# A change to a kernel

A Trainium2 kernel in raw Bass. Each change is traced through the code before it is run; then its result is given, and at the end why.

## The inputs

From the reference program:

~~~python
D_MODEL = 1024
BATCH = 1
SEQ = 1024
DEPTH = 1
DEC_BATCH = 8
DEC_SEQ = 4
PAST_LEN = 1024
PAGE_SIZE = 128
N_HEADS = 8
HEAD_DIM = 64
N_KV_HEADS = 2
GROUP = N_HEADS // N_KV_HEADS
NSA_WIDTH = N_HEADS * HEAD_DIM
KV_WIDTH = N_KV_HEADS * HEAD_DIM
CMP_LEN = 32
CMP_STRIDE = 16
CMP_HIDDEN = 128
SLC_BLK = 64
TOP_N = 16
WINDOW = 512
Q_BLOCK = 128
ROPE_THETA = 10000.0
ATTN_SCALE = HEAD_DIM ** -0.5
FORCE_BONUS = 1e4
NEG_INF = -1e30
GMLP_WIDTH = 512
GMLP_GROUPS = 8
GMLP_GROUP_DIM = GMLP_WIDTH // GMLP_GROUPS
GMLP_CHUNK = 128
N_MEM = 256
CROSS_HEADS = 4
CROSS_HEAD_DIM = D_MODEL // CROSS_HEADS
CROSS_SCALE = CROSS_HEAD_DIM ** -0.5
D_FF = -(-8 * D_MODEL // (3 * 256)) * 256
NORM_EPS = 1e-6
IN_SIZES = (NSA_WIDTH, KV_WIDTH, KV_WIDTH, KV_WIDTH, KV_WIDTH, KV_WIDTH, KV_WIDTH, N_HEADS * 3,
            GMLP_WIDTH, GMLP_WIDTH, D_MODEL, D_MODEL)
IN_WIDTH = sum(IN_SIZES)
IN_SPLITS = tuple(sum(IN_SIZES[:i + 1]) for i in range(len(IN_SIZES) - 1))
~~~

The reference program's inputs, by name, type and shape:

~~~text
x_prompt: float32 [1, 1024, 1024]
x_sample: float32 [8, 4, 1024]
mem_prompt: float32 [1, 256, 1024]
cache_cmp_k: float32 [1, 80, 128, 2, 64]
cache_cmp_v: float32 [1, 80, 128, 2, 64]
cache_slc_k: float32 [1, 80, 128, 2, 64]
cache_slc_v: float32 [1, 80, 128, 2, 64]
page_table: int32 [8, 8]
state_win_k: float32 [1, 8, 512, 2, 64]
state_win_v: float32 [1, 8, 512, 2, 64]
cache_mem_k: float32 [1, 8, 256, 4, 256]
cache_mem_v: float32 [1, 8, 256, 4, 256]
g_mix: float32 [1, 1024]
w_in: float32 [1, 1024, 4376]
cmp_pe: float32 [1, 2, 32, 64]
cmp_w1: float32 [1, 2, 32, 64, 128]
cmp_w2: float32 [1, 2, 128, 64]
gmlp_ln_g: float32 [1, 512]
gmlp_ln_b: float32 [1, 512]
gmlp_ws: float32 [1, 8, 128, 128]
gmlp_bs: float32 [1, 8, 128]
w_branch_a: float32 [1, 512, 1024]
w_branch_b: float32 [1, 512, 1024]
w_out: float32 [1, 1024, 1024]
g_cross: float32 [1, 1024]
g_mem: float32 [1, 1024]
w_cq: float32 [1, 1024, 1024]
w_ck: float32 [1, 1024, 1024]
w_cv: float32 [1, 1024, 1024]
w_co: float32 [1, 1024, 1024]
g_ffn: float32 [1, 1024]
w_gate: float32 [1, 1024, 2816]
w_up: float32 [1, 1024, 2816]
w_down: float32 [1, 2816, 1024]
g_final: float32 [1024]
~~~

## The kernel

This version passes the check below. Parts that the changes do not touch are left out, as marked.

~~~python
from contextlib import ExitStack
import numpy as np
import concourse.bass as bass
from concourse import mybir
# ... lines 5 to 10 stand in the diff
D = 1024
KD = D // P
NP = 1024
NB = 8
NS = 4
TS = NB * NS
T = NP + TS
NT = NP // P
CH = 3
C = T // CH
HD = 64
G = 4
CMP = 63
SRC = NB + 1
PAIRS = 512
PAGES = 8
N_POOL = 80
WIN = 512
NM = 256
FF = 2816
KF = FF // P
EPS = 1e-6
NEG = -1e30
# ... lines 34 to 87 left out
class Chain:
    def __init__(self, eng, sem):
        self.eng, self.sem, self.n = eng, sem, 0
    def __call__(self, ins):
        self.n += 1
        ins.then_inc(self.sem, 1)
        self.eng.wait_ge(self.sem, self.n)
class Stream:
    def __init__(self, sem, name, tiles, sets, loads=1):
        self.tiles, self.sets, self.loads = tiles, sets, loads
        self.w_in = [sem(f"{name}_w{s}") for s in range(2)]
        self.done = sem(f"{name}_done")
        self.freed = sem(f"{name}_freed")
    def load(self, sp, copies):
        with sp.Fori(0, self.tiles // 2) as it:
            for s in range(2):
                sp.wait_ge(self.done, 6 * it + 3 * s + 3)
                for dst, src in copies(2 * it + s, s):
                    sp.dma_start(dst, src).then_inc(self.w_in[s], 16)
    def multiply(self, pe, groups):
        pe.sem_inc(self.done, 6)
        with pe.Fori(0, self.tiles // 2) as it:
            for s in range(2):
                pe.wait_ge(self.w_in[s], 16 * self.loads * it + 16 * self.loads)
                for c in range(CH):
                    pe.wait_ge(self.freed, 6 * it + 3 * s + c + 1)
                    for out, terms in groups((3 * s + c) % self.sets, s, c):
                        for j, (lhsT, rhs) in enumerate(terms):
                            last = pe.matmul(out, lhsT, rhs, start=j == 0, stop=j == len(terms) - 1)
                    last.then_inc(self.done, 1)
    def take(self, eng, use):
        eng.sem_inc(self.freed, self.sets)
        with eng.Fori(0, self.tiles // 2) as it:
            for s in range(2):
# ... lines 122 to 127 stand in the diff
    with ExitStack() as top, nc.allow_non_contiguous_dma(reason="small tables"):
        taken = []
        def sem(name):
            taken.append(nc.alloc_semaphore(name))
            return taken[-1]
        def clear_semaphores():
            nc.clear_and_free_semaphores(taken)
            nc.all_engine_barrier()
            taken.clear()
        def sb(ctx, name, shape, dt=F32):
            return ctx.enter_context(nc.sbuf_tensor(name, shape, dt))
# ... lines 139 to 185 stand in the diff
        tp = banks(ctx, 4)
        const_in, ones_set = sem("const_in"), sem("ones_set")
        x_in = [sem(f"x_in{s}") for s in range(3)]
        turned = [sem(f"x_turned{h}") for h in range(2)]
        taken = [sem(f"x_taken{h}") for h in range(2)]
        with nc.Block() as block:
            @block.sync
            def _(sp):
                sp.dma_start(ident[:], i["c_ident"]).then_inc(const_in, 16)
                sp.dma_start(xin[0:TS, 2, :], i["x_sample"].rearrange("b s d -> (b s) d")).then_inc(x_in[2], 16)
                with sp.Fori(0, NT // 2) as it:
                    for s in range(2):
                        sp.wait_ge(turned[1], 2 * it + s + 1)
                        sp.dma_start(xin[:, s, :], i["x_prompt"][0, bass.ds((2 * it + s) * P, P), :]).then_inc(x_in[s], 16)
            @block.gpsimd
            def _(pool):
                pool.memset(ones[:], 1.0).then_inc(ones_set, 1)
            def turn(pe, h, s, rows, src):
                for k in range(4):
                    last = pe.transpose(tp[2 * h + s][:, k * P:k * P + rows], src[:, (4 * h + k) * P:(4 * h + k + 1) * P],
                                        ident[0:rows, 0:rows])
                last.then_inc(turned[h], 1)
            @block.tensor
            def _(pe):
                pe.wait_ge(const_in, 16 * 6)
                pe.sem_inc(turned[0], 2)
                pe.sem_inc(turned[1], 2)
# ... lines 213 to 219 left out
                for h in range(2):
                    pe.wait_ge(taken[h], NT + 1)
                    turn(pe, h, 0, TS, xin[0:TS, 2, :])
            def take(eng, h, copy):
                eng.sem_inc(taken[h], 2)
# ... lines 225 to 229 left out
                eng.wait_ge(turned[h], NT + 3)
# ... lines 231 to 233 left out
            def _(act):
                for n, name in enumerate(("g_mix", "g_cross", "g_mem", "g_ffn")):
                    act.dma_start(gains[:, n, :], i[name][0].rearrange("(k p) -> p k", p=P)).then_inc(const_in, 16)
                act.dma_start(gains[:, 4, :], i["g_final"].rearrange("(k p) -> p k", p=P)).then_inc(const_in, 16)
                take(act, 0, act.copy)
            @block.vector
            def _(dve):
                take(dve, 1, dve.tensor_copy)
def norm(nc, name, sem, sb, banks, src, dst, width, chunks, gains, g, ones):
    n = width // chunks
    with ExitStack() as ctx:
        sq = sb(ctx, f"{name}_sq", [P, 2, KD, n])
        part = sb(ctx, f"{name}_part", [P, chunks, n])
        std = sb(ctx, f"{name}_std", [P, chunks, n])
        ps = banks(ctx, chunks)
        squared, summed, spread, rooted, chain = (sem(f"{name}_{x}") for x in ("squared", "summed", "spread", "rooted", "chain"))
        with nc.Block() as block:
            @block.scalar
            def _(act):
                for c in range(chunks):
                    if c >= 2:
                        act.wait_ge(summed, c - 1)
                    act.square(sq[:, c % 2], src[:, 0:KD, c * n:(c + 1) * n]).then_inc(squared, 1)
                for c in range(chunks):
                    act.wait_ge(chain, c + 1)
                    act.sqrt(std[:, c], std[:, c]).then_inc(rooted, 1)
            @block.tensor
            def _(pe):
                for c in range(chunks):
                    pe.wait_ge(summed, c + 1)
                    pe.matmul(ps[c][:, 0:n], ones[:], part[:, c], start=True, stop=True).then_inc(spread, 1)
            @block.vector
            def _(dve):
                for c in range(chunks):
                    dve.wait_ge(squared, c + 1)
                    dve.tensor_reduce(part[:, c], sq[:, c % 2].rearrange("p k t -> p t k"), X, ALU.add).then_inc(summed, 1)
                ch = Chain(dve, chain)
                for c in range(chunks):
                    dve.wait_ge(spread, c + 1)
                    ch(dve.tensor_scalar(std[:, c], ps[c][:, 0:n], 1.0 / D, EPS, ALU.mult, ALU.add))
                for c in range(chunks):
                    dve.wait_ge(rooted, c + 1)
                    ch(dve.reciprocal(part[:, c], std[:, c]))
# ... lines 277 to 282 stand in the diff
        slots = sb(ctx, "in_w", [P, 4, KD, P])
        ps = banks(ctx, 6)
        parts = [(Stream(sem, "q", 4, 6, loads=2), qk, ACT.Copy, 0), (Stream(sem, "kv", 6, 6), qk[:, 4:10], ACT.Copy, 2),
                 (Stream(sem, "uv", 8, 6), uv, ACT.Gelu_apprx_tanh, 0)]
        def q_load(n, s):
            return [(slots[:, s, :, HD * h:HD * h + HD], w[:, :, bass.ds(n * HD + G * HD * h, HD)]) for h in range(2)]
        with nc.Block() as block:
            @block.sync
            def _(sp):
                parts[0][0].load(sp, q_load)
                parts[1][0].load(sp, lambda n, s: [(slots[:, 2 + s], w[:, :, bass.ds(4 * P + n * P, P)])])
                sp.wait_ge(parts[0][0].done, 6 + 3 * 4)
                parts[2][0].load(sp, lambda n, s: [(slots[:, s], w[:, :, bass.ds(U_COL + n * P, P)])])
            @block.tensor
            def _(pe):
                for n, (st, _, _, slot) in enumerate(parts):
                    if n:
                        before = parts[n - 1][0]
                        pe.wait_ge(before.freed, before.sets + 3 * before.tiles)
                    st.multiply(pe, lambda b, s, c: [(ps[b][:, 0:C], [(slots[:, slot + s, k, :], hT[:, k, cols(c)]) for k in range(KD)])])
            @block.scalar
            def _(act):
                for st, dst, func, _ in parts:
                    st.take(act, lambda n, b, c: act.activation(dst[:, bass.ds(n, 1), cols(c)].rearrange("p a t -> p (a t)"),
                                                                ps[b][:, 0:C], func))
ROPED = (0, 1, 2, 3, 4, 6, 8)
def rope(nc, i, sem, sb, banks, qk):
    with ExitStack() as ctx:
# ... lines 311 to 314 left out
        ps = banks(ctx, 2)
        table_in, rotated, done, sin_done = sem("table_in"), sem("rotated"), sem("roped"), sem("rope_sin")
        cos_done = sem("rope_cos")
        units = [(tile, c) for tile in ROPED for c in range(CH)]
        with nc.Block() as block:
            @block.sync
            def _(sp):
                for dst, name in ((cos, "c_cos"), (sin, "c_sin"), (rot, "c_rot")):
                    sp.dma_start(dst[:], i[name]).then_inc(table_in, 16)
            @block.tensor
            def _(pe):
                pe.wait_ge(table_in, 48)
                for u, (tile, c) in enumerate(units):
                    if u >= 2:
                        pe.wait_ge(sin_done, u - 1)
                    pe.matmul(ps[u % 2][:, 0:C], rot[:], qk[:, tile, cols(c)], start=True, stop=True).then_inc(rotated, 1)
            @block.gpsimd
            def _(pool):
                pool.wait_ge(table_in, 48)
                for u, (tile, c) in enumerate(units):
                    if u >= 2:
                        pool.wait_ge(done, u - 1)
                    pool.tensor_tensor(t[:, u % 2, 1], qk[:, tile, cols(c)], cos[:, cols(c)], ALU.mult).then_inc(cos_done, 1)
# ... lines 338 to 349 left out
def rows_and_gmlp(nc, i, o, sem, sb, banks, hT, qk, uv, vtok, gates, ident):
    with ExitStack() as ctx:
# ... lines 352 to 367 left out
        ps = banks(ctx, 8)
        loaded, lane0, lane_in, ws_turned, ws_kept = sem("gm_loaded"), sem("lane0"), sem("lane_in"), sem("ws_turned"), sem("ws_kept")
        a_full, b_full, v_full, s_full = (sem(f"rw_{x}_full") for x in "abvs")
        copied, v_kept, v_rooted, var_ready, chain, vn_ready, s_used = (
# ... lines 372 to 376 left out
        after = []
# ... lines 378 to 382 left out
        def at(t):
            return slice(t * P, t * P + rows(t))
        with nc.Block() as block:
# ... lines 386 to 403 left out
            def _(pool):
# ... lines 405 to 408 left out
                for t in range(NT + 1):
# ... lines 410 to 412 left out
                    for n, name in enumerate(("cmp_k", "cmp_v", "slc_k", "slc_v", "win_k", "win_v")):
                        if t < NT:
                            if n >= 4 and t < 4:
                                continue
                            dst = o[f"new_{name}_p"][0, 0].rearrange(flat)
                            r0 = t * P - (WIN if n >= 4 else 0)
                            dst = dst[r0:r0 + P]
                        elif n < 4:
                            dst = o[f"new_{name}_s"][0].rearrange("b s h d -> (b s) (h d)")
                        else:
                            dst = o[f"new_{name}_s"][0, :, WIN - NS:WIN].rearrange("b s h d -> b s (h d)")
# ... lines 424 to 487 left out
            def _(dve):
                ch = Chain(dve, chain)
# ... lines 490 to 543 left out
        ps = banks(ctx, 8)
        loaded, table_in, chain = sem("cmp_loaded"), sem("cmp_table"), sem("cmp_chain")
# ... lines 546 to 548 left out
        summed, bias_sum, bias_kept, gelu_done, out_done = (sem(f"cmp_{x}") for x in ("summed", "bsum", "bias", "gelu", "out"))
        rest_kept = sem("cmp_rest")
        halves = [(0, 5), (5, SRC)]
# ... lines 552 to 571 left out
            def _(sp):
                sp.dma_start(table[:], i["page_table"].rearrange("(o b) j -> o (b j)", o=1)).then_inc(table_in, 16)
                for k in range(2):
                    sp.dma_start(w1[:, k], i["cmp_w1"][0, k].rearrange("(j a) d f -> (a d) j f", a=2)).then_inc(loaded, 16)
                    sp.dma_start(pe_in[:, k], i["cmp_pe"][0, k].rearrange("(j a) d -> (a d) j", a=2)).then_inc(loaded, 16)
                sp.dma_start(w2[:], i["cmp_w2"][0].rearrange("k f d -> f k d")).then_inc(loaded, 16)
                gather(sp, 0)
            @block.gpsimd
            def _(pool):
                gather(pool, 1)
# ... lines 582 to 664 left out
            def _(act):
                keep(act, 0, act.copy)
            @block.vector
            def _(dve):
                keep(dve, 1, dve.tensor_copy)
                dve.wait_ge(out_done, 2)
                for n in range(3):
                    b0, b1 = 4 * n, min(4 * n + 4, SRC)
                    dve.tensor_copy(cv[:, b0:b1, :].rearrange("p b c -> p (b c)"), ps[n][0:CMP, 0:(b1 - b0) * P])
# ... lines 674 to 688 left out
        ps = banks(ctx, 4)
# ... lines 690 to 693 left out
        pv, chain, out_turned, out_kept = sem("at_pv"), sem("at_chain"), sem("at_out_turned"), sem("at_out_kept")
        units = [(t, None, None, "cmp") if n < 0 else (t, n // 4, n // 2 % 2, ("sel", "win")[n % 2])
                 for t in range(NT) for n in range(-1, 16)]
# ... lines 697 to 713 left out
            def _(sp):
                for dst, name in ((diag, "c_diag"), (far, "c_far"), (seen, "c_seen"), (hidden, "c_hidden")):
                    sp.dma_start(dst[:], i[name]).then_inc(loaded, 16)
# ... lines 717 to 877 left out
def attend_sample(nc, i, o, sem, sb, banks, qk, uv, gates, ck, cv, oT, ident):
# ... lines 879 to 881 left out
    with ExitStack() as ctx:
# ... lines 883 to 905 left out
        chain, ready, expd, cmp_p, probs_ready, summed, small_mm = (sem(f"sa_{x}") for x in ("chain", "ready", "exp", "cmp_p", "probs", "summed", "mm"))
        small_kept = sem("sa_small_kept")
        per = 12 + 1 + 4
        def gather(eng, q):
            eng.wait_ge(table_in, 16)
            for grp in range(2):
                for v, (pool, state) in enumerate((("cache_slc_k", "state_win_k"), ("cache_slc_v", "state_win_v"))):
                    pages = i[pool][0].rearrange("g p h d -> g p (h d)")
                    for bb in range(4):
# ... lines 915 to 923 left out
                        with eng.Fori(0, PAGES // 2) as j:
                            at = eng.value_load(table[0:1, bass.ds(2 * j + (b * PAGES + q), 1)], min_val=0, max_val=N_POOL - 1)
# ... lines 926 to 929 left out
        with nc.Block() as block:
            @block.sync
            def _(sp):
                sp.dma_start(table[:], i["page_table"].rearrange("(o b) j -> o (b j)", o=1)).then_inc(table_in, 16)
                for dst, name in ((same, "c_same"), (shared, "c_shared"), (new, "c_new"), (old, "c_old"), (row_of, "c_row_of"),
                                  (hg, "c_hg"), (block_no, "c_block")):
                    src = i[name].rearrange("p x j -> p (x j)") if name == "c_hg" else i[name]
# ... lines 937 to 941 left out
            def _(pool):
                pool.memset(q_rows[:], 0.0).then_inc(zeroed, 1)
                gather(pool, 1)
# ... lines 945 to 948 left out
            def _(pe):
# ... lines 950 to 954 left out
                def turn_keys(b):
                    grp, bb = b // 4, b % 4
                    load = 8 * grp + bb
# ... lines 958 to 985 left out
                for grp in range(2):
# ... lines 987 to 1010 left out
                    for b in range(b0, b0 + 4):
                        load = 8 * grp + 4 + b % 4
# ... lines 1013 to 1015 left out
                        terms = [(v[:, j], pT[:, j, r]) for j in range(12)]
# ... lines 1017 to 1021 left out
            def keep(eng, copy, which, grp, ns):
                for n in ns:
# ... lines 1024 to 1027 left out
                    src = tp[n % 2]
# ... lines 1029 to 1056 left out
            def _(dve):
                ch = Chain(dve, chain)
# ... lines 1059 to 1064 left out
                for grp in range(2):
# ... lines 1066 to 1097 left out
                    dve.tensor_scalar(probs[:, PW:PC], probs[:, PW:PC], one[:, 11:12], small[:, 1, 2:3], ALU.mult, ALU.mult).then_inc(probs_ready, 1)
# ... lines 1099 to 1104 left out
def merge(nc, i, sem, sb, banks, hT, oT, uv, qk):
# ... lines 1106 to 1108 left out
    with ExitStack() as ctx:
        slots = sb(ctx, "mg_w", [P, 2, 24, P])
        free = uv[:, 4:8, :].rearrange("p a t -> p (a t)")
        sg = free[:, 0:4 * C].rearrange("p (b m t) -> p b m t", b=2, m=2)
        prod = free[:, 4 * C:8 * C].rearrange("p (b m t) -> p b m t", b=2, m=2)
        ps = banks(ctx, 8)
        st = Stream(sem, "mg", 8, 2, loads=5)
        gated, chain = sem("mg_gated"), sem("mg_chain")
        with nc.Block() as block:
            @block.sync
            def _(sp):
                st.load(sp, lambda n, s: [
                    (slots[:, s, 0:8], w[:, :, bass.ds(GA_COL + n * P, P)]),
                    (slots[:, s, 8:16], w[:, :, bass.ds(GB_COL + n * P, P)]),
                    (slots[0:HD, s, 16:20], wa[0, :, :, bass.ds(n * P, P)]),
                    (slots[HD:P, s, 16:20], wa[1, :, :, bass.ds(n * P, P)]),
                    (slots[:, s, 20:24], wb[:, :, bass.ds(n * P, P)])])
            @block.tensor
            def _(pe):
                st.multiply(pe, lambda b, s, c: [
                    (ps[4 * b][:, 0:C], [(slots[:, s, k], hT[:, k, cols(c)]) for k in range(8)]),
                    (ps[4 * b + 1][:, 0:C], [(slots[:, s, 8 + k], hT[:, k, cols(c)]) for k in range(8)]),
                    (ps[4 * b + 2][:, 0:C], [(slots[:, s, 16 + k], oT[:, k, cols(c)]) for k in range(4)]),
                    (ps[4 * b + 3][:, 0:C], [(slots[:, s, 20 + k], uv[:, k, cols(c)]) for k in range(4)])])
            @block.scalar
            def _(act):
                with act.Fori(0, 4) as it:
                    for j in range(6):
                        act.wait_ge(st.done, 6 * it + j + 7)
                        act.wait_ge(chain, 18 * it + 3 * j + 3)
                        for m in range(2):
                            last = act.activation(sg[:, j % 2, m], ps[4 * (j % 2) + m][:, 0:C], ACT.Sigmoid)
                        last.then_inc(gated, 1)
            @block.vector
            def _(dve):
                dve.sem_inc(st.freed, 2)
                dve.sem_inc(chain, 6)
                with dve.Fori(0, 4) as it:
                    for j in range(6):
                        b = j % 2
                        dve.wait_ge(gated, 6 * it + j + 1)
                        dve.wait_ge(chain, 18 * it + 3 * j + 3)
                        dve.tensor_tensor(prod[:, b, 0], sg[:, b, 0], ps[4 * b + 2][:, 0:C], ALU.mult).then_inc(chain, 1)
                        dve.tensor_tensor(prod[:, b, 1], sg[:, b, 1], ps[4 * b + 3][:, 0:C], ALU.mult).then_inc(chain, 1)
                        dve.wait_ge(chain, 18 * it + 3 * j + 8)
# ... lines 1154 to 1225 stand in the diff
        hmT = sb(outer, "hmT", [P, KD, NM])
        with ExitStack() as ctx:
            rows = sb(ctx, "mem_rows", [P, 2, D])
            tp = banks(ctx, 4)
            mem_in, turned = sem("mem_in"), sem("mem_turned")
            with nc.Block() as block:
                @block.sync
                def _(sp):
                    sp.dma_start(rows[:], i["mem_prompt"][0].rearrange("(m p) c -> p m c", p=P)).then_inc(mem_in, 16)
                @block.tensor
                def _(pe):
                    pe.wait_ge(mem_in, 16)
                    for m in range(2):
                        for h in range(2):
                            for k in range(4):
                                last = pe.transpose(tp[2 * m + h][:, k * P:(k + 1) * P], rows[:, m, (4 * h + k) * P:(4 * h + k + 1) * P], ident[:])
                            last.then_inc(turned, 1)
                @block.vector
                def _(dve):
                    for m in range(2):
                        for h in range(2):
                            dve.wait_ge(turned, 2 * m + h + 1)
                            dve.tensor_copy(memT[:, 4 * h:4 * h + 4, m * P:(m + 1) * P], tp[2 * m + h][:].rearrange("p (k c) -> p k c", k=4))
        norm(nc, "mem", sem, sb, banks, memT, hmT, NM, 1, gains, g, ones)
        with ExitStack() as ctx:
            slots = sb(ctx, "mem_w", [P, 2, KD, 512])
            rows = memT[:].rearrange("p k m -> p (k m)").rearrange("p (m c) -> p m c", m=2)
            ps = banks(ctx, 4)
            w_in = [sem(f"mem_w{s}") for s in range(2)]
            done, kept, turned, row_kept, stored = (sem(f"mkv_{x}") for x in ("done", "kept", "turned", "rows", "stored"))
            with nc.Block() as block:
                @block.sync
                def _(sp):
                    for n in range(4):
                        if n >= 2:
                            sp.wait_ge(done, (4, 8)[n - 2])
                        w = i[("w_ck", "w_cv")[n // 2]][0].rearrange("(k p) n -> p k n", p=P)
                        sp.dma_start(slots[:, n % 2], w[:, :, (n % 2) * 512:(n % 2) * 512 + 512]).then_inc(w_in[n % 2], 16)
                    for n, (src, name) in enumerate(((rows, "new_mem_k_p"), (mv, "new_mem_v_p"))):
                        sp.wait_ge(row_kept, 4 * n + 4)
                        sp.dma_start(o[name][0, 0].rearrange("(m p) h d -> p m (h d)", p=P), src[:]).then_inc(stored, 16)
                    sp.wait_ge(stored, 32)
                @block.tensor
                def _(pe):
                    for n in range(8):
                        pe.wait_ge(w_in[n // 4], 16)
# ... lines 1272 to 1276 left out
                        last.then_inc(done, 1)
# ... lines 1278 to 1295 left out
                def _(act):
                    for n in range(8):
                        act.wait_ge(done, n + 1)
                        act.copy(mkT[:, n, :], ps[n % 2][:, 0:NM]).then_inc(kept, 1)
                @block.vector
                def _(dve):
                    for u in range(8):
                        dve.wait_ge(turned, u + 1)
                        if u < 4:
                            dst = rows[:, u // 2, 512 * (u % 2):512 * (u % 2) + 512]
                        else:
                            dst = mv[:, u % 2, 512 * (u // 2 - 2):512 * (u // 2 - 2) + 512]
                        dve.tensor_copy(dst, ps[2 + u % 2][:]).then_inc(row_kept, 1)
CSCALE = (D // 4) ** -0.5
def cross_prompt(nc, sem, sb, banks, uv, qk, mkT, mv, ident):
    with ExitStack() as ctx:
# ... lines 1312 to 1316 left out
        ps = banks(ctx, 6)
        q_in, score, peak, expd, normed, pt, pt_kept, pv, out_kept, chain = (
# ... lines 1319 to 1321 left out
            def _(pool):
                with pool.Fori(0, NT // 2) as it:
                    for s in range(2):
                        pool.wait_ge(score, 8 * it + 4 * s + 4)
                        pool.tensor_copy(qt[:, s], uv[:, :, bass.ds((2 * it + s) * P, P)]).then_inc(q_in, 1)
# ... lines 1327 to 1389 left out
def cross_sample(nc, i, sem, sb, banks, uv, qk, ident):
    with ExitStack() as ctx:
# ... lines 1392 to 1400 left out
        zeroed, q_ready, keys, score, peak, expd, normed, pt, pt_kept, pv, chain = (
# ... lines 1402 to 1404 left out
        loads = [(name, 4 * grp + b) for grp in range(2) for name in ("cache_mem_k", "cache_mem_v") for b in range(4)]
        with nc.Block() as block:
# ... lines 1407 to 1417 left out
            def _(pool):
                pool.memset(q_rows[:], 0.0).then_inc(zeroed, 1)
            @block.tensor
            def _(pe):
                pe.wait_ge(q_ready, KD)
                for grp in range(2):
# ... lines 1424 to 1446 left out
                    for bb in range(4):
# ... lines 1448 to 1450 left out
                        for k in range(KD):
                            r = 32 * bb + NS * (k // 2)
                            at = k * TS + NS * b
# ... lines 1454 to 1467 left out
            def _(act):
                for grp in keep(act, act.copy, 1):
                    act.wait_ge(peak, grp + 1)
                    act.activation(probs[:, grp], sc[grp][:, 0:NM], ACT.Exp, bias=one[:, grp, 0:1], scale=CSCALE,
                                   accum_out=one[:, grp, 1:2]).then_inc(expd, 1)
# ... lines 1473 to 1517 left out
            def _(act):
                keep(act, 0, act.copy)
            @block.vector
            def _(dve):
                keep(dve, 1, dve.tensor_copy)
# ... lines 1523 to 1552 left out
~~~

## The check

Each version is built for the chip and then run in the instruction-level simulator with its race detector on. The run must end, and the outputs must be finite and agree with the reference within bounds. A version can fail by a data race, a semaphore race, a deadlock, NaN or inf, wrong values, a read of memory that it has not written, or a refusal by the build. The simulator fills memory that was never written with NaN and refuses most reads of bytes that still belong to an earlier tile.

## Change 1, to the kernel above

~~~diff
--- before.py
+++ after.py
@@ -5,6 +5,7 @@
 ALU = mybir.AluOpType
 ACT = mybir.ActivationFunctionType
 F32 = mybir.dt.float32
+F32R = mybir.dt.float32r
 I32 = mybir.dt.int32
 X = mybir.AxisListType.X
 P = 128
@@ -122,6 +123,62 @@
                 for c in range(CH):
                     eng.wait_ge(self.done, 6 * it + 3 * s + c + 7)
                     use(2 * it + s, (3 * s + c) % self.sets, c).then_inc(self.freed, 1)
+class SplitStream:
+    def __init__(self, sb, sem, ctx, name, depth, sets):
+        self.sets = sets
+        self.raw = sb(ctx, f"{name}_raw", [P, 2, depth, P])
+        self.w_hi = sb(ctx, f"{name}_w_hi", [P, 2, depth, P], F32R)
+        self.w_lo = sb(ctx, f"{name}_w_lo", [P, 2, depth, P], F32R)
+        self.w_in = [sem(f"{name}_w{s}") for s in range(2)]
+        self.rounded, self.split, self.passed, self.done, self.freed = (
+            sem(f"{name}_{x}") for x in ("rounded", "split", "passed", "done", "freed"))
+    def load(self, sp, first, tiles, copies):
+        with sp.Fori(0, tiles // 2) as it:
+            for s in range(2):
+                sp.wait_ge(self.split, 2 * it + (first + s + 1))
+                for dst, src in copies(2 * it + s, self.raw[:, s]):
+                    sp.dma_start(dst, src).then_inc(self.w_in[s], 16)
+    def start_split(self, pool):
+        pool.sem_inc(self.split, 2)
+    def split_weights(self, pool, first, tiles, depth):
+        with pool.Fori(0, tiles // 2) as it:
+            for s in range(2):
+                raw, hi, lo = (x[:, s, 0:depth] for x in (self.raw, self.w_hi, self.w_lo))
+                pool.wait_ge(self.w_in[s], 32 * it + (16 * first + 32))
+                pool.wait_ge(self.done, 6 * it + (3 * first + 3 * s + 3))
+                pool.sem_inc(self.passed, 1)
+                pool.tensor_copy(hi, raw).then_inc(self.rounded, 1)
+                pool.wait_ge(self.rounded, 2 * it + (first + s + 1))
+                pool.sem_inc(self.passed, 1)
+                pool.tensor_tensor(lo, raw, hi.bitcast(F32), ALU.subtract).then_inc(self.split, 1)
+    def start_multiply(self, pe):
+        pe.sem_inc(self.done, 6)
+    def multiply(self, pe, first, tiles, groups, ready=None):
+        with pe.Fori(0, tiles // 2) as it:
+            for s in range(2):
+                pe.wait_ge(self.split, 2 * it + (first + s + 3))
+                for c in range(CH):
+                    if ready is not None:
+                        pe.wait_ge(ready, c + 1)
+                    pe.wait_ge(self.freed, 6 * it + (3 * first + 3 * s + c + 1))
+                    for out, k0, terms in groups((3 * s + c) % self.sets, c):
+                        for k, (x_hi, x_lo) in enumerate(terms):
+                            hi, lo = self.w_hi[:, s, k0 + k, :], self.w_lo[:, s, k0 + k, :]
+                            pe.matmul(out, hi, x_hi, start=k == 0, stop=False)
+                            pe.matmul(out, hi, x_lo, start=False, stop=False)
+                            last = pe.matmul(out, lo, x_hi, start=False, stop=k == len(terms) - 1)
+                    last.then_inc(self.done, 1)
+    def start_take(self, eng):
+        eng.sem_inc(self.freed, self.sets)
+    def take(self, eng, first, tiles, use):
+        with eng.Fori(0, tiles // 2) as it:
+            for s in range(2):
+                for c in range(CH):
+                    eng.wait_ge(self.done, 6 * it + (3 * first + 3 * s + c + 7))
+                    use(2 * it + s, (3 * s + c) % self.sets, c).then_inc(self.freed, 1)
+def halves(raw, src, depth):
+    h = depth // 2
+    return [(raw[:, 0:h], src[:, 0:h]), (raw[:, h:depth], src[:, h:depth])]
 def cols(c):
     return slice(c * C, c * C + C)
 def build(nc, i, o):
@@ -139,47 +196,55 @@
         def banks(ctx, n):
             return [ctx.enter_context(nc.psum_tensor(f"bank{k}_{nc.next_id()}", [P, 512], F32)) for k in range(n)]
         xT = sb(top, "xT", [P, KD, T])
-        hT = sb(top, "hT", [P, KD, T])
         ident = sb(top, "ident", [P, P])
         ones = sb(top, "ones", [P, P])
         gains = sb(top, "gains", [P, 5, KD])
         G_MIX, G_CROSS, G_MEM, G_FFN, G_FINAL = range(5)
+        def halved(ctx, name):
+            return sb(ctx, f"{name}_hi", [P, KD, T], F32R), sb(ctx, f"{name}_lo", [P, KD, T], F32R)
         load_x(nc, i, sem, sb, banks, xT, ident, ones, gains)
-        norm(nc, "mix", sem, sb, banks, xT, hT, T, CH, gains, G_MIX, ones)
         with ExitStack() as mid:
             qk = sb(mid, "qk", [P, 10, T])
-            uv = sb(mid, "uv", [P, 8, T])
-            with ExitStack() as att:
-                vtok = sb(att, "vtok", [P, NT, 2, P])
-                gates = sb(att, "gates", [P, NT + 1, 24])
+            with ExitStack() as mix:
+                hT = sb(mix, "hT", [P, KD, T])
+                norm(nc, "mix", sem, sb, banks, xT, hT, T, CH, gains, G_MIX, ones)
+                uv = sb(mix, "uv", [P, 8, T])
+                vtok = sb(mix, "vtok", [P, NT, 2, P])
+                gates = sb(mix, "gates", [P, NT + 1, 24])
                 project(nc, i, sem, sb, banks, hT, qk, uv)
                 rope(nc, i, sem, sb, banks, qk)
                 rows_and_gmlp(nc, i, o, sem, sb, banks, hT, qk, uv, vtok, gates, ident)
-                ck = sb(att, "ck", [P, SRC, CMP])
-                cv = sb(att, "cv", [CMP, SRC, P])
-                compress(nc, i, o, sem, sb, banks, uv, ck, cv, ident)
-                oT = sb(att, "oT", [P, G, T])
-                attend_prompt(nc, i, sem, sb, banks, qk, vtok, gates, ck, cv, oT, ident)
-                attend_sample(nc, i, o, sem, sb, banks, qk, uv, gates, ck, cv, oT, ident)
-                clear_semaphores()
-                merge(nc, i, sem, sb, banks, hT, oT, uv, qk)
-            add_product(nc, "out", sem, sb, banks, i["w_out"][0], qk, xT, KD)
-            norm(nc, "cross", sem, sb, banks, xT, hT, T, CH, gains, G_CROSS, ones)
-            plain_product(nc, "cq", sem, sb, banks, i["w_cq"][0], hT, uv)
+                with ExitStack() as att:
+                    ck = sb(att, "ck", [P, SRC, CMP])
+                    cv = sb(att, "cv", [CMP, SRC, P])
+                    compress(nc, i, o, sem, sb, banks, uv, ck, cv, ident)
+                    oT = sb(att, "oT", [P, G, T])
+                    attend_prompt(nc, i, sem, sb, banks, qk, vtok, gates, ck, cv, oT, ident)
+                    attend_sample(nc, i, o, sem, sb, banks, qk, uv, gates, ck, cv, oT, ident)
+                    clear_semaphores()
+                    merge(nc, i, sem, sb, banks, hT, oT, uv, qk)
+            cqT = sb(mid, "cqT", [P, KD, T])
+            with ExitStack() as parts:
+                hi, lo = halved(parts, "mix")
+                add_product(nc, "out", sem, sb, banks, i["w_out"][0], qk, hi, lo, xT)
+                norm_split(nc, "cross", sem, sb, banks, xT, hi, lo, gains, G_CROSS, ones)
+                plain_product(nc, "cq", sem, sb, banks, i["w_cq"][0], hi, lo, cqT)
             with ExitStack() as mem:
                 mkT = sb(mem, "mkT", [P, KD, NM])
                 mv = sb(mem, "mv", [P, 2, D])
                 memory(nc, i, o, sem, sb, banks, mkT, mv, ident, ones, gains, G_MEM)
-                cross_prompt(nc, sem, sb, banks, uv, qk, mkT, mv, ident)
-            cross_sample(nc, i, sem, sb, banks, uv, qk, ident)
-            add_product(nc, "co", sem, sb, banks, i["w_co"][0], qk, xT, KD)
-        norm(nc, "ffn", sem, sb, banks, xT, hT, T, CH, gains, G_FFN, ones)
+                cross_prompt(nc, sem, sb, banks, cqT, qk, mkT, mv, ident)
+            cross_sample(nc, i, sem, sb, banks, cqT, qk, ident)
+            with ExitStack() as parts:
+                hi, lo = halved(parts, "cross")
+                add_product(nc, "co", sem, sb, banks, i["w_co"][0], qk, hi, lo, xT)
         with ExitStack() as ffn:
-            aT = sb(ffn, "aT", [P, KF, T])
-            gate_up(nc, i, sem, sb, banks, hT, aT)
-            add_product(nc, "down", sem, sb, banks, i["w_down"][0], aT, xT, KF)
-        norm(nc, "final", sem, sb, banks, xT, hT, T, CH, gains, G_FINAL, ones)
-        store_y(nc, o, sem, sb, banks, hT, ident)
+            hi, lo = halved(ffn, "ffn")
+            norm_split(nc, "ffn", sem, sb, banks, xT, hi, lo, gains, G_FFN, ones)
+            feed_forward(nc, i, sem, sb, banks, hi, lo, xT)
+        yT = sb(top, "yT", [P, KD, T])
+        norm(nc, "final", sem, sb, banks, xT, yT, T, CH, gains, G_FINAL, ones)
+        store_y(nc, o, sem, sb, banks, yT, ident)
 def load_x(nc, i, sem, sb, banks, xT, ident, ones, gains):
     with ExitStack() as ctx:
         xin = sb(ctx, "xin", [P, 3, D])
@@ -277,6 +342,56 @@
                     for k in range(KD):
                         dve.scalar_tensor_tensor(dst[:, k, c * n:(c + 1) * n], src[:, k, c * n:(c + 1) * n], gains[:, g, k:k + 1],
                                                  part[:, c], ALU.mult, ALU.mult)
+def norm_split(nc, name, sem, sb, banks, src, hi, lo, gains, g, ones):
+    units = [(c, k) for c in range(CH) for k in range(KD)]
+    with ExitStack() as ctx:
+        sq = sb(ctx, f"{name}_sq", [P, 2, KD, C])
+        part = sb(ctx, f"{name}_part", [P, CH, C])
+        h = sb(ctx, f"{name}_h", [P, 4, C])
+        ps = banks(ctx, CH)
+        squared, summed, spread, rooted, chain, scaled, rounded, split = (
+            sem(f"{name}_{x}") for x in ("squared", "summed", "spread", "rooted", "chain", "scaled", "rounded", "split"))
+        with nc.Block() as block:
+            @block.scalar
+            def _(act):
+                for c in range(CH):
+                    if c >= 2:
+                        act.wait_ge(summed, c - 1)
+                    act.square(sq[:, c % 2], src[:, 0:KD, cols(c)]).then_inc(squared, 1)
+                for c in range(CH):
+                    act.wait_ge(chain, c + 1)
+                    act.sqrt(part[:, c], part[:, c]).then_inc(rooted, 1)
+                for u, (c, k) in enumerate(units):
+                    act.wait_ge(scaled, u + 1)
+                    act.copy(hi[:, k, cols(c)], h[:, u % 4]).then_inc(rounded, 1)
+            @block.tensor
+            def _(pe):
+                for c in range(CH):
+                    pe.wait_ge(summed, c + 1)
+                    pe.matmul(ps[c][:, 0:C], ones[:], part[:, c], start=True, stop=True).then_inc(spread, 1)
+            @block.gpsimd
+            def _(pool):
+                for u, (c, k) in enumerate(units):
+                    pool.wait_ge(rounded, u + 1)
+                    pool.tensor_tensor(lo[:, k, cols(c)], h[:, u % 4], hi[:, k, cols(c)].bitcast(F32), ALU.subtract).then_inc(split, 1)
+            @block.vector
+            def _(dve):
+                for c in range(CH):
+                    dve.wait_ge(squared, c + 1)
+                    dve.tensor_reduce(part[:, c], sq[:, c % 2].rearrange("p k t -> p t k"), X, ALU.add).then_inc(summed, 1)
+                ch = Chain(dve, chain)
+                for c in range(CH):
+                    dve.wait_ge(spread, c + 1)
+                    ch(dve.tensor_scalar(part[:, c], ps[c][:, 0:C], 1.0 / D, EPS, ALU.mult, ALU.add))
+                for c in range(CH):
+                    dve.wait_ge(rooted, c + 1)
+                    ch(dve.reciprocal(part[:, c], part[:, c]))
+                    for k in range(KD):
+                        u = KD * c + k
+                        if u >= 4:
+                            dve.wait_ge(split, u - 3)
+                        dve.scalar_tensor_tensor(h[:, u % 4], src[:, k, cols(c)], gains[:, g, k:k + 1],
+                                                 part[:, c], ALU.mult, ALU.mult).then_inc(scaled, 1)
 def project(nc, i, sem, sb, banks, hT, qk, uv):
     w = i["w_in"][0].rearrange("(k p) n -> p k n", p=P)
     with ExitStack() as ctx:
@@ -1154,72 +1269,127 @@
                         dve.sem_inc(st.freed, 1)
                         dve.tensor_tensor(qk[:, bass.ds(2 * it + j // 3, 1), cols(j % 3)].rearrange("p a t -> p (a t)"),
                                           prod[:, b, 0], prod[:, b, 1], ALU.add).then_inc(chain, 1)
-def add_product(nc, name, sem, sb, banks, w, src, xT, k_tiles):
+def add_product(nc, name, sem, sb, banks, w, src, hi, lo, xT):
     w = w.rearrange("(k p) n -> p k n", p=P)
     with ExitStack() as ctx:
-        slots = sb(ctx, f"{name}_w", [P, 2, k_tiles, P])
         ps = banks(ctx, 6)
-        st = Stream(sem, name, KD, 6)
+        st = SplitStream(sb, sem, ctx, name, KD, 6)
+        rounded, split = sem(f"{name}_x_rounded"), sem(f"{name}_x_split")
         with nc.Block() as block:
             @block.sync
             def _(sp):
-                st.load(sp, lambda n, s: [(slots[:, s], w[:, :, bass.ds(n * P, P)])])
+                st.load(sp, 0, KD, lambda n, raw: halves(raw, w[:, :, bass.ds(n * P, P)], KD))
+            @block.gpsimd
+            def _(pool):
+                st.start_split(pool)
+                st.split_weights(pool, 0, KD, KD)
             @block.tensor
             def _(pe):
-                st.multiply(pe, lambda b, s, c: [(ps[b][:, 0:C], [(slots[:, s, k, :], src[:, k, cols(c)]) for k in range(k_tiles)])])
+                st.start_multiply(pe)
+                st.multiply(pe, 0, KD, lambda b, c: [(ps[b][:, 0:C], 0, [(hi[:, k, cols(c)], lo[:, k, cols(c)]) for k in range(KD)])],
+                            ready=split)
+            @block.scalar
+            def _(act):
+                for c in range(CH):
+                    act.copy(hi[:, :, cols(c)], src[:, 0:KD, cols(c)]).then_inc(rounded, 1)
             @block.vector
             def _(dve):
+                for c in range(CH):
+                    dve.wait_ge(rounded, c + 1)
+                    dve.tensor_tensor(lo[:, :, cols(c)], src[:, 0:KD, cols(c)], hi[:, :, cols(c)].bitcast(F32), ALU.subtract).then_inc(split, 1)
                 def use(n, b, c):
                     x = xT[:, bass.ds(n, 1), cols(c)].rearrange("p a t -> p (a t)")
                     return dve.tensor_tensor(x, x, ps[b][:, 0:C], ALU.add)
-                st.take(dve, use)
-def plain_product(nc, name, sem, sb, banks, w, src, dst):
+                st.start_take(dve)
+                st.take(dve, 0, KD, use)
+def plain_product(nc, name, sem, sb, banks, w, hi, lo, dst):
     w = w.rearrange("(k p) n -> p k n", p=P)
     with ExitStack() as ctx:
-        slots = sb(ctx, f"{name}_w", [P, 2, KD, P])
         ps = banks(ctx, 6)
-        st = Stream(sem, name, KD, 6)
+        st = SplitStream(sb, sem, ctx, name, KD, 6)
         with nc.Block() as block:
             @block.sync
             def _(sp):
-                st.load(sp, lambda n, s: [(slots[:, s], w[:, :, bass.ds(n * P, P)])])
+                st.load(sp, 0, KD, lambda n, raw: halves(raw, w[:, :, bass.ds(n * P, P)], KD))
+            @block.gpsimd
+            def _(pool):
+                st.start_split(pool)
+                st.split_weights(pool, 0, KD, KD)
             @block.tensor
             def _(pe):
-                st.multiply(pe, lambda b, s, c: [(ps[b][:, 0:C], [(slots[:, s, k, :], src[:, k, cols(c)]) for k in range(KD)])])
+                st.start_multiply(pe)
+                st.multiply(pe, 0, KD, lambda b, c: [(ps[b][:, 0:C], 0, [(hi[:, k, cols(c)], lo[:, k, cols(c)]) for k in range(KD)])])
             @block.scalar
             def _(act):
-                st.take(act, lambda n, b, c: act.copy(dst[:, bass.ds(n, 1), cols(c)].rearrange("p a t -> p (a t)"), ps[b][:, 0:C]))
-def gate_up(nc, i, sem, sb, banks, hT, aT):
-    wg, wu = (i[n][0].rearrange("(k p) n -> p k n", p=P) for n in ("w_gate", "w_up"))
+                st.start_take(act)
+                st.take(act, 0, KD, lambda n, b, c: act.copy(dst[:, bass.ds(n, 1), cols(c)].rearrange("p a t -> p (a t)"), ps[b][:, 0:C]))
+def feed_forward(nc, i, sem, sb, banks, hi, lo, xT):
+    DEPTH = 6
+    GROUPS = [(f, min(DEPTH, KF - f)) for f in range(0, KF, DEPTH)]
+    wg, wu, wd = (i[n][0].rearrange("(k p) n -> p k n", p=P) for n in ("w_gate", "w_up", "w_down"))
     with ExitStack() as ctx:
-        slots = sb(ctx, "gu_w", [P, 2, 2, KD, P])
-        sg = sb(ctx, "silu", [P, 3, C])
+        a_hi = sb(ctx, "a_hi", [P, DEPTH, T], F32R)
+        a_lo = sb(ctx, "a_lo", [P, DEPTH, T], F32R)
+        sg = sb(ctx, "silu", [P, 2, C])
+        act_t = sb(ctx, "ff_act", [P, 2, C])
         ps = banks(ctx, 6)
-        st = Stream(sem, "gu", KF, 3, loads=2)
-        silu = sem("silu_done")
+        st = SplitStream(sb, sem, ctx, "ff", 2 * KD, 3)
+        silu, chain = sem("ff_silu"), sem("ff_chain")
+        plan, at = [], 0
+        for f, size in GROUPS:
+            plan.append((at, at + size, f, size))
+            at += size + KD
         with nc.Block() as block:
             @block.sync
             def _(sp):
-                st.load(sp, lambda n, s: [(slots[:, s, 0], wg[:, :, bass.ds(n * P, P)]), (slots[:, s, 1], wu[:, :, bass.ds(n * P, P)])])
+                for up_at, down_at, f, size in plan:
+                    st.load(sp, up_at, size, lambda n, raw: [(raw[:, 0:KD], wg[:, :, bass.ds(n * P + f * P, P)]),
+                                                            (raw[:, KD:2 * KD], wu[:, :, bass.ds(n * P + f * P, P)])])
+                    st.load(sp, down_at, KD, lambda n, raw: halves(raw, wd[:, f:f + size, bass.ds(n * P, P)], size))
+            @block.gpsimd
+            def _(pool):
+                st.start_split(pool)
+                for up_at, down_at, f, size in plan:
+                    st.split_weights(pool, up_at, size, 2 * KD)
+                    st.split_weights(pool, down_at, KD, size)
             @block.tensor
             def _(pe):
-                st.multiply(pe, lambda b, s, c: [(ps[2 * b + m][:, 0:C], [(slots[:, s, m, k, :], hT[:, k, cols(c)]) for k in range(KD)])
-                                                 for m in range(2)])
+                st.start_multiply(pe)
+                for up_at, down_at, f, size in plan:
+                    st.multiply(pe, up_at, size, lambda b, c: [
+                        (ps[2 * b + m][:, 0:C], m * KD, [(hi[:, k, cols(c)], lo[:, k, cols(c)]) for k in range(KD)]) for m in range(2)])
+                    pe.wait_ge(chain, 6 + 3 * CH * (f + size))
+                    st.multiply(pe, down_at, KD, lambda b, c: [
+                        (ps[2 * b][:, 0:C], 0, [(a_hi[:, k, cols(c)], a_lo[:, k, cols(c)]) for k in range(size)])])
             @block.scalar
             def _(act):
-                with act.Fori(0, KF // 2) as it:
-                    for j in range(6):
-                        act.wait_ge(st.done, 6 * it + j + 7)
-                        act.wait_ge(st.freed, 6 * it + j + 1)
-                        act.activation(sg[:, j % 3], ps[2 * (j % 3)][:, 0:C], ACT.Silu).then_inc(silu, 1)
+                for up_at, _, f, size in plan:
+                    with act.Fori(0, size // 2) as it:
+                        for j in range(6):
+                            act.wait_ge(st.done, 6 * it + (CH * up_at + j + 7))
+                            act.wait_ge(chain, 18 * it + (3 * (CH * f + j) + 1))
+                            act.activation(sg[:, j % 2], ps[2 * (j % 3)][:, 0:C], ACT.Silu).then_inc(silu, 1)
             @block.vector
             def _(dve):
-                dve.sem_inc(st.freed, 3)
-                with dve.Fori(0, KF // 2) as it:
-                    for j in range(6):
-                        dve.wait_ge(silu, 6 * it + j + 1)
-                        dve.tensor_tensor(aT[:, bass.ds(2 * it + j // 3, 1), cols(j % 3)].rearrange("p a t -> p (a t)"),
-                                          sg[:, j % 3], ps[2 * (j % 3) + 1][:, 0:C], ALU.mult).then_inc(st.freed, 1)
+                dve.sem_inc(chain, 6)
+                st.start_take(dve)
+                for up_at, down_at, f, size in plan:
+                    with dve.Fori(0, size // 2) as it:
+                        for j in range(6):
+                            u = CH * f + j
+                            a = act_t[:, j % 2]
+                            to_hi, to_lo = (x[:, bass.ds(2 * it + j // 3, 1), cols(j % 3)].rearrange("p a t -> p (a t)") for x in (a_hi, a_lo))
+                            dve.wait_ge(silu, 6 * it + (u + 1))
+                            dve.tensor_tensor(a, sg[:, j % 2], ps[2 * (j % 3) + 1][:, 0:C], ALU.mult).then_inc(chain, 1)
+                            dve.wait_ge(chain, 18 * it + (3 * u + 7))
+                            dve.sem_inc(st.freed, 1)
+                            dve.tensor_copy(to_hi, a).then_inc(chain, 1)
+                            dve.wait_ge(chain, 18 * it + (3 * u + 8))
+                            dve.tensor_tensor(to_lo, a, to_hi.bitcast(F32), ALU.subtract).then_inc(chain, 1)
+                    def use(n, b, c):
+                        x = xT[:, bass.ds(n, 1), cols(c)].rearrange("p a t -> p (a t)")
+                        return dve.tensor_tensor(x, x, ps[2 * b][:, 0:C], ALU.add)
+                    st.take(dve, down_at, KD, use)
 def memory(nc, i, o, sem, sb, banks, mkT, mv, ident, ones, gains, g):
     with ExitStack() as outer:
         memT = sb(outer, "memT", [P, KD, NM])
~~~

### Trace

1. The diff, hunk by hunk.
 - `F32R` is added.
 - `SplitStream` is added: `raw`, `w_hi`, `w_lo` of shape `[P, 2, depth, P]`, and semaphores `w_in[2]`, `rounded`, `split`, `passed`, `done`, `freed`. `halves` cuts a weight load into two DMAs.
 - `build` rescopes `hT`, `uv`, `vtok`, `gates`, `ck`, `cv` and `oT`. It adds `cqT`, `yT` and the `hi`/`lo` pairs `[P, 8, 1056]`.
 - `norm_split` is added: `sq`, an in-place `part`, a ring `h` of four, three banks.
 - `add_product` and `plain_product` move to `SplitStream` with six banks.
 - `feed_forward` replaces `gate_up` and the down product: `a_hi`, `a_lo`, `silu`, `ff_act`, six banks in three pairs.

2. Space. C = 352, and an `[P, 8, T]` F32 buffer takes 33792 bytes. Top: 33792 + 512 + 512 + 160 = 34976. With `qk` (42240): 77216. The mix scope adds 33792 + 33792 + 8192 + 864 = 153856 in all, then `ck`, `cv`, `oT` (2268 + 4608 + 16896) give 177628. This live set matches the old one, and `merge` with 24576 reaches 202204 as before.

3. The `parts` scope: 77216 + 33792 (`cqT`) + 67584 = 178592. `SplitStream` at depth 8 adds 3 × 8192, giving 203168. `norm_split` adds `sq` 22528, `part` 4224 and `h` 5632, giving 210976. The Trainium skill gives about 208 KiB usable, which is 212992, so 2016 bytes remain. It fits, although a few unseen small constants share that margin. `feed_forward`: 34976 + 67584 + 50688 + 5632 + 49152 = 208032, which fits. The memory and cross scopes no longer hold `hT`, so they shrink.

4. Does anything read a freed buffer? `merge` uses `hT`, `oT`, `uv` inside `mix`. Afterwards none of these is read, while `qk` and `xT` are. `plain_product` writes all eight tiles and three column ranges of `cqT` before `cross_prompt` reads it in place of `uv`, with the same shape. `hi`/`lo` for "mix" are written by `add_product` over all KD rows, then rewritten by `norm_split` in a later Block, then read by `plain_product`. `yT` is written by `norm` before `store_y`. The local `halves` list in `compress` shadows the new function only there.

5. `SplitStream.load` against the split. For tile N = first + 2·it + s the load waits `split >= N + 1`. The preset is 2, so this needs N − 1 splits, which is tiles 0..N−2, the last user of slot s. N=0 waits 1 (2 present). N=5 waits 6, which is 2+4. `first` takes the values 0, 6, 14, 20, 28, 34, 42, 46, all even, so the slot parity holds.

6. `w_in`: `32 * it + (16 * first + 32)`. Each slot has had first/2 tiles of two DMAs, 16·first in all. At first=6, it=0 the wait is 128 = 3·32 + 32. Could increments of a later load fill it? The next load into that slot waits for this tile's `split`, so only the two wanted DMAs are in flight, and their full total is needed.

7. Slot reuse of `w_hi`: the wait `done >= 3N + 3` against preset 6 means 3(N−1) products, so tile N−2 is fully multiplied. `rounded >= N + 1` stands between Pool's copy and its subtract, so the Q7 warning about consecutive Pool instructions is met. The subtract of tile N−2 precedes the rewrite through `split`, the load and `w_in`. PE waits `split >= N + 3` = 2 + (N+1). `passed` is never waited on, and it does not alter any count.

8. PE and banks. With idx = 3N + c, PE waits `freed >= idx + 1`. With sets=6, that is idx−5 takes, so the same bank's previous take is complete. With sets=3 the bank pair is c, and idx−2 takes are complete. The taker waits `done >= idx + 7` = 6 + idx + 1. Each accumulation starts only with `start=k == 0` on the hi·hi product, and each open group owns its own bank, so no `first_mm` clears another group's bits.

9. `add_product`: ACT writes `hi` by column range and raises `rounded`. DVE waits c+1, writes `lo`, raises the outer `split`. PE waits `ready` c+1, which covers both halves. DVE reaches `start_take` after the three subtracts, while PE at worst waits on `freed`. No cycle forms: the subtracts depend only on ACT. The name `f"{name}_x_split"` differs from the stream's `f"{name}_split"`.

10. `norm_split`, the in-place `part`. Could the DVE rewrite it while PE reads it? `dve.wait_ge(spread, c + 1)` closes that. ACT's in-place sqrt follows `chain` c+1. The reciprocal follows `rooted` c+1, and `Chain` waits for it before the scaled products. ACT finishes all three square roots before any `hi` copy, and these do not depend on the ring, so no deadlock arises.

11. The ring `h`. At u=4 DVE waits `split >= 1`, so unit 0 has been subtracted by Pool, and Pool's start followed ACT's copy. At u=12 it waits 9, units 0..8. At u=23 it waits 20, units 0..19, and slot 3 last held unit 19. Pool waits `rounded`, and ACT waited `scaled`, so Pool's read of `h` follows DVE's write. `part[:, c]` is untouched meanwhile.

12. `feed_forward`, the up part. `plan` = (0,6,0,6), (14,20,6,6), (28,34,12,6), (42,46,18,4). Let U be the global unit. After `tensor_tensor` DVE waits 3U+7 = 6+3U+1, and after `to_hi` it waits 3U+8. ACT waits 3U+1 = 6+3(U−2)+1, so `sg[U%2]` has been read. U=0 needs 1 with 6 present; U=65 needs 196. The reuse of `act_t`: before unit U, the wait in unit U−1 for 3U+5 exceeds 3U+3, the count at which unit U−2 ended. `CH*f` is 0, 18, 36 or 54, so parity holds. `silu` waits U+1.

13. PSUM release in the up part: `freed` is raised by a sequencer increment, which can run before engine work finishes. Does it free a bank still being read? `dve.wait_ge(chain, ... + 7)` stands before it, so the product has completed; ACT's read ended before `silu`. Earlier `take` increments at a group boundary are also ahead of it, because VectorE's queue is strict FIFO and a later product has completed.

14. The down part. PE waits `chain >= 6 + 9·(f + size)`: 60 for the first group, 204 for the last. Every `a_lo` write is then done. DVE rewrites `a_hi` in the next group only after its take of all 24 down products, each behind `done`, so PE has finished reading. Down idx reuses `ps[2*c]` after idx−3 is freed. The repeated read-modify-write of `xT` is separated by many completed DVE instructions and chain waits.

15. Weights: `m * KD` picks gate 0:8 or up 8:16 of the 16-deep slot. Down uses depth 6 (halves of 3) and 4 (halves of 2). Rows f..f+size of `wd` match `a_hi` rows 0..size; the groups sum to 22. The lambdas are called within their own pass, so `f` and `size` are current.

16. Legality: weights arrive by F32 to F32 DMA, so HWDGE does no cast. Every F32R operand is written as F32R by an engine, and both matmul operands are F32R with N = 352 ≤ 512. Pool touches no PSUM. All two-input DVE operands start at partition 0. Dropping the lo·lo term loses only a second-order error. The Trainium skill does not say what further shape rules float32r has, so some doubt remains there.

17. No fault was found. The riskiest new access is the `freed` increment before DVE's later reads in `feed_forward`, closed by the wait on `18 * it + (3 * u + 7)`. The residual risks are the 2016-byte margin in `norm_split` and float32r rules or accuracy. The forecast is a pass.

Verdict before the run: it passes the check (chance of passing: 77 in 100).

### Result

The version passed the check.

## Why change 1 passed

A near version failed with a data race:

~~~text
RaceCondition: Single-core race (core 0)
WRITE(silu) without proper synchronization with prior op READ(silu) which is DVE instruction #1572, but this WRITE is only synchronized with DVE instructions through #1571.
Prior Instruction I-16191 : DVE TensorTensor wait:S[ff_silu]>=R[DVE_tmp_16188] out=[dt.float32@ff_act_set:[[704, 128], [1, 352]]] in=[dt.float32@silu_set:[[704, 128], [1, 352]], dt.float32@bank3_13454_set:[[512, 128], [1, 352]]] op=AluOpType.mult  update:S[ff_chain]++1
[cut]
~~~

From that version to this one:

~~~diff
--- before.py
+++ after.py
@@ -1359,5 +1359,5 @@
                     st.multiply(pe, up_at, size, lambda b, c: [
                         (ps[2 * b + m][:, 0:C], m * KD, [(hi[:, k, cols(c)], lo[:, k, cols(c)]) for k in range(KD)]) for m in range(2)])
-                    pe.wait_ge(chain, 3 * CH * (f + size))
+                    pe.wait_ge(chain, 6 + 3 * CH * (f + size))
                     st.multiply(pe, down_at, KD, lambda b, c: [
                         (ps[2 * b][:, 0:C], 0, [(a_hi[:, k, cols(c)], a_lo[:, k, cols(c)]) for k in range(size)])])
@@ -1368,9 +1368,9 @@
                         for j in range(6):
                             act.wait_ge(st.done, 6 * it + (CH * up_at + j + 7))
-                            if j >= 2 or f > 0:
-                                act.wait_ge(chain, 18 * it + (3 * (CH * f + j) - 3))
+                            act.wait_ge(chain, 18 * it + (3 * (CH * f + j) + 1))
                             act.activation(sg[:, j % 2], ps[2 * (j % 3)][:, 0:C], ACT.Silu).then_inc(silu, 1)
             @block.vector
             def _(dve):
+                dve.sem_inc(chain, 6)
                 st.start_take(dve)
                 for up_at, down_at, f, size in plan:
@@ -1382,8 +1382,8 @@
                             dve.wait_ge(silu, 6 * it + (u + 1))
                             dve.tensor_tensor(a, sg[:, j % 2], ps[2 * (j % 3) + 1][:, 0:C], ALU.mult).then_inc(chain, 1)
-                            dve.wait_ge(chain, 18 * it + (3 * u + 1))
+                            dve.wait_ge(chain, 18 * it + (3 * u + 7))
                             dve.sem_inc(st.freed, 1)
                             dve.tensor_copy(to_hi, a).then_inc(chain, 1)
-                            dve.wait_ge(chain, 18 * it + (3 * u + 2))
+                            dve.wait_ge(chain, 18 * it + (3 * u + 8))
                             dve.tensor_tensor(to_lo, a, to_hi.bitcast(F32), ALU.subtract).then_inc(chain, 1)
                     def use(n, b, c):
~~~

The easiest place to break is the two-slot `silu` buffer in `feed_forward`. ACT writes `sg[:, j % 2]` for unit U while the DVE product of unit U−2 may still be reading that slot.

The passing code waits in every iteration: `act.wait_ge(chain, 18 * it + (3 * (CH * f + j) + 1))`. With the preset `dve.sem_inc(chain, 6)`, 3U+1 = 6 + 3(U−2) + 1, which is exactly the completion of that product.

The near version put the wait under `if j >= 2 or f > 0`. This is a Python test on the unrolled `j`, so in the first group it drops the wait for j = 0 and 1 in every trip of the `Fori`, not only the first. Unit 6 (it=1, j=0) then has only `st.done` as its own wait. That leads back through `freed` with 3 preset: PE for unit 6 waits 7, so products 0 to 3 are known complete and product 4 is not. ACT's earlier wait for unit 5, `chain` at 3·5 − 3 = 12, also covers DVE only through the last instruction of unit 3, the one just before product 4.

The message fits. The unsynchronized read is the DVE `TensorTensor` on `silu` and `bank3`, and `ps[2 * (j % 3) + 1]` is bank 3 at j=1 and j=4. The slot read at j=1 is rewritten at j=3, which keeps its wait, while the slot read at j=4 is rewritten at j=0 of the next trip, which has none. That the write is unit 6 is likely, since the message does not name it.

The other edits move the remaining waits by the same 6. The rule comes from the code and the message: where one engine refills a slot that another engine reads, with no barrier between, each slot rewrite needs a wait covering its last read.

The trace in hindsight. The forecast was right. Step 12 decided it: "ACT waits 3U+1 = 6+3(U−2)+1, so `sg[U%2]` has been read", with U=0 needing 1 of 6 and U=65 needing 196. Those values recount correctly, as do the 60 and 204 of step 14 and the 2016 bytes of step 3. Step 17 ranks the `freed` increment as riskiest, while the near run broke at the `silu` rewrite, which step 12 had closed. The result settles, for the build and the simulator, the doubts about space in `norm_split`, float32r operand rules and accuracy. Behaviour on a chip was not run. The small constants in step 3's margin were an unseen quantity.

To carry over. When a ring buffer is refilled inside a `Fori` with an unrolled inner loop, check that a first-use exemption is made by presetting the semaphore and not by a Python `if` on the inner index, which drops the wait in every later trip too.
